# A change to a kernel

A Trainium2 kernel in Tile. Each change is traced through the code before it is run; then its result is given, and at the end why.

## The inputs

From the reference program:

~~~python
D_MODEL = 2048
BATCH = 1
SEQ = 256
DEPTH = 2
DEC_BATCH = 8
DEC_SEQ = 4
PAST_LEN = 2048
PAGE_SIZE = 128
S5_WIDTH = D_MODEL // 2
CONV_WIDTH = D_MODEL - S5_WIDTH
S5_GROUP_CH = 16
S5_GROUPS = S5_WIDTH // S5_GROUP_CH
S5_STATE = 64
IN_COLS = S5_WIDTH + 2 * CONV_WIDTH
CONV_K = 31
D_FF = (11 * D_MODEL) // 4
FFN_K = 3
PE_DIM = 256
LN_EPS = 1e-5
DT_MIN = 1e-3
DT_MAX = 1e-1
ALPHA = (2.0 * DEPTH) ** 0.25
BETA = (8.0 * DEPTH) ** -0.25
kernel_name = "hymba_s5_conformer_convffn_deepnorm_step"
~~~

The reference program's inputs, by name, type and shape:

~~~text
x_prompt: float32 [1, 256, 2048]
x_sample: float32 [8, 4, 2048]
state_s5_re: float32 [2, 8, 64, 64]
state_s5_im: float32 [2, 8, 64, 64]
cache_conv: float32 [2, 8, 30, 1024]
cache_ffn_conv: float32 [2, 8, 2, 11264]
p_prompt: float32 [2, 1, 256, 256]
p_sample: float32 [2, 8, 4, 256]
w_in: float32 [2, 2048, 3072]
s5_lam_re: float32 [2, 64, 64]
s5_lam_im: float32 [2, 64, 64]
s5_log_dt: float32 [2, 64]
s5_b_re: float32 [2, 64, 64, 16]
s5_b_im: float32 [2, 64, 64, 16]
s5_c_re: float32 [2, 64, 16, 64]
s5_c_im: float32 [2, 64, 16, 64]
s5_d: float32 [2, 64, 16]
s5_w_glu: float32 [2, 1024, 1024]
conv_w: float32 [2, 31, 1024]
conv_b: float32 [2, 1024]
conv_ln_g: float32 [2, 1024]
conv_ln_b: float32 [2, 1024]
w_out: float32 [2, 2048, 2048]
ln1_g: float32 [2, 2048]
ln1_b: float32 [2, 2048]
ffn_w_up: float32 [2, 2048, 11264]
ffn_conv_w: float32 [2, 3, 11264]
ffn_conv_b: float32 [2, 11264]
ffn_w_down: float32 [2, 5632, 2048]
ln2_g: float32 [2, 2048]
ln2_b: float32 [2, 2048]
pe_w: float32 [2, 256, 2048]
pe_w_gate: float32 [2, 2048, 2048]
ln3_g: float32 [2, 2048]
ln3_b: float32 [2, 2048]
~~~

## The kernel

This version passes the check below. Parts that the changes do not touch are left out, as marked.

~~~python
from contextlib import ExitStack
import concourse.bass as bass
import concourse.tile as tile
from concourse import mybir
from concourse.masks import make_identity
F32 = mybir.dt.float32
F32R = mybir.dt.float32r
I32 = mybir.dt.int32
AF = mybir.ActivationFunctionType
OP = mybir.AluOpType
P = 128
DM = 2048
KD = DM // P
SEQ = 256
NB = 8
NT = 4
TOK = SEQ + NB * NT
DEPTH = 2
GROUPS = 64
ST = 64
CIN = 16
NPAIR = GROUPS // 2
S5C = 8
CVC = 8
CK = 31
FF = 44
FH = (15, 15, 14)
PEK = 2
EPS = 1e-5
ALPHA = (2.0 * DEPTH) ** 0.25
CW = 30 + SEQ + 1
CS = CK - 1 + NT + 1
CBW = CW + NB * CS
STW = CBW - 3
EW = 2 + SEQ + NB * 6
TG = TOK // 3
STEP = 4
NCH = TOK // STEP
UB = 8
SB = 8
SPLIT_AHEAD = 2
RAW_BUFS = 4
SUB_BUFS = 5
LO_BUFS = 4
RATE = (0.45, 0.45)
SETUP_RATE = 0.6
BANK = 1400.0
TICK = 2
U_LAG = 4000.0
BACK_LAG = 4000.0
LOAD_LAG = 4000.0
PS_LAG = 1500.0
PJ_LAG = 2500.0
W1 = 8
LOOK = 1
EV_GAP = 8
NATIVE = 8
U4_CUT = (4,12)
PRM = {}
_o = 0
for _n, _w in (("ln1_g", 16), ("ln1_b", 16), ("ln2_g", 16), ("ln2_b", 16),
               ("conv_b", 8), ("conv_ln_g", 8), ("conv_ln_b", 8), ("s5_d", 8),
               ("ffn_conv_w0", 88), ("ffn_conv_w1", 88), ("ffn_conv_w2", 88), ("ffn_conv_b", 88)):
    PRM[_n] = _o
    _o += _w
NPRM = _o
NMIX = PRM["ffn_conv_w0"]
EPARTS = ((0, 1, 2), (3, 4, 5, 6), (7,), (8, 9, 10), (11, 12, 13, 14), (15,))
def _order(mat, ms, ks, g):
    ms, ks = list(ms), list(ks)
    out = [(mat, k, m) for k in ks for m in ms[:g]]
    for m in ms[g:]:
        out += [(mat, k, m) for k in ks]
    return out
def layer_phases():
    ph = [("u0", _order("w_in", range(4), range(KD), 4))]
    for j in range(CVC):
        ph.append((f"p{j}", _order("w_in", [8 + j, 16 + j], range(KD), 0)))
        if j == 4:
            ph.append(("u1", _order("w_in", [4, 5], range(KD), 0)))
    ph.append(("u2", _order("w_in", [6], range(KD), 0)))
    ph.append(("u4", _order("w_in", [7], range(KD), 0)))
    ph.append(("oc", _order("w_out", range(KD), range(8, 16), 4)))
    ph.append(("g", _order("s5_w_glu", range(8), range(8), 4)))
    ph.append(("os", _order("w_out", range(KD), range(8), 4)))
    for z, ms in enumerate(EPARTS[:3]):
# ... lines 87 to 101 left out
PHASES = layer_phases()
NBLK = sum(len(b) for _, b in PHASES)
NUNIT = NBLK // UB
assert NUNIT * UB == NBLK
class Meter:
    def __init__(self, core, eng):
        self.core, self.eng = core, eng
    def __getattr__(self, name):
        f = getattr(self.eng, name)
        def call(out, *args, **kw):
            n = 1
            for d in out.shape[1:]:
                n *= d
            self.core.dve_t += 70.0 + n / 0.96
            return f(out, *args, **kw)
        return call
class Pair:
    def __init__(self, *t):
        self.t = t
    def __getitem__(self, ix):
        return self.t[ix[1]]
class Core:
    def __init__(self, tc, a, ctx):
        self.tc, self.nc, self.a, self.ctx = tc, tc.nc, a, ctx
        self.V = Meter(self, tc.nc.vector)
        self.pe_t = self.pe_l = self.dve_t = 0.0
        self.scan = None
        self.rate = SETUP_RATE
        self.bg = []
        self.late, self.timed = [], []
# ... lines 132 to 140 left out
    def stream_dma(self, upto):
        upto = min(upto, self.nblk // UB - 1)
        while self.next_dma <= upto:
            u = self.next_dma
            t = self.wp.tile([P, UB * P], F32, tag="wraw", name="wraw", bufs=RAW_BUFS)
            self.nc.sync.dma_start(t, self.a["wts"][u])
            self.raw[u] = t
            self.next_dma += 1
    def stream_hi(self, upto):
        upto = min(upto, self.nblk // SB - 1)
        while self.next_hi <= upto:
# ... lines 152 to 159 left out
            hi = self.wp.tile([P, SB * P], F32R, tag="whi", name="whi", bufs=SUB_BUFS)
# ... lines 161 to 163 left out
    def stream_lo(self, upto):
        upto = min(upto, self.nblk // SB - 1)
        while self.next_lo <= upto:
# ... lines 167 to 171 left out
            lo = self.wp.tile([P, SB * P], F32R, tag="wlo", name="wlo", bufs=LO_BUFS)
# ... lines 173 to 176 left out
    def next_block(self):
# ... lines 178 to 188 left out
        return [w[:, o * P:(o + 1) * P] for w in self.sub[s]]
    def start(self, gen, rate):
        b = [gen, rate, 0.0]
        self.bg.append(b)
        return b
    def defer(self, n, fn):
        self.late.append([n, fn])
    def at(self, ns, fn):
        self.timed.append((self.pe_t + ns, fn))
    def run_timed(self, force=False):
        for x in list(self.timed):
            if force or x[0] <= self.pe_t:
                self.timed.remove(x)
                x[1]()
    def flush(self):
        while self.late:
            self.late.pop(0)[1]()
    def tick(self):
        for x in self.late:
            x[0] -= 1
        while self.late and self.late[0][0] <= 0:
            self.late.pop(0)[1]()
        self.run_timed()
        if self.scan:
            self.scan[2] = min(self.scan[2] + self.rate * (self.pe_t - self.pe_l), BANK)
            while self.scan and self.scan[2] > 0 and self.step(self.scan):
                pass
        self.pe_l = self.pe_t
        for b in list(self.bg):
            if b is self.scan:
                continue
            b[2] = min(b[2] + b[1], 2 * b[1])
            while b[2] > 0 and self.step(b):
                pass
    def step(self, b):
# ... lines 224 to 226 left out
        except StopIteration:
            if b in self.bg:
                self.bg.remove(b)
            if b is self.scan:
                self.scan = None
            return False
        if cost is None:
            return False
        b[2] -= self.dve_t - t if b is self.scan else cost
        return True
    def finish(self, b):
        while b in self.bg:
            self.step(b)
            self.run_timed(True)
    def both(self, main, side):
        on = [main, side]
        while on:
            for g in list(on):
                try:
                    x = next(g)
                except StopIteration:
                    on.remove(g)
                    break
                if x is not None:
                    yield x
                    break
            else:
                yield None
    def pipeline(self, n, stages):
        last = max(d for d, _ in stages)
        for t in range(n + last):
            for d, f in stages:
                if 0 <= t - d < n:
                    f(t - d)
            if t >= last:
                yield
    def lazy(self, gen):
        self.lz, self.lz_n = gen, 0
    def need(self, k):
        while self.lz is not None and self.lz_n <= k + LOOK:
            try:
                next(self.lz)
                self.lz_n += 1
            except StopIteration:
                self.lz = None
    def acc_tile(self):
        while self.evq and self.evq[0][0] <= self.acc_n - 5:
            self.evict()
        self.acc_n += 1
        return self.ps.tile([P, 512], F32, tag="acc", name="acc", bufs=5)
    def evict(self):
        self.evq.pop(0)[1]()
        self.ev_pos = self.pos
    def sums(self, blocks):
        tot = {}
        for _, k, m in blocks:
            tot[m] = tot.get(m, 0) + 1
        return tot, {m: 0 for m in tot}, {}
    def run(self, blocks, xs, evac, sums=None, wide=False):
        nc = self.nc
        tot, seen, accs = sums or self.sums(blocks)
        for _, k, m in blocks:
            w = self.next_block()
            if m not in accs:
                if wide and len(accs) == 4:
                    accs[m] = (1 << 30, self.ps.tile([P, 512], F32, tag="one", name="acc5", bufs=1))
# ... lines 293 to 298 left out
            if len(w) == 1:
                self.pe_t += 485.0
                nc.tensor.matmul(out, w[0], self.x32[k], start=first, stop=last)
            else:
                xh, xl = xs(k)
                self.pe_t += 369.0
                nc.tensor.matmul(out, w[0], xh, start=first, stop=False)
                nc.tensor.matmul(out, w[0], xl, start=False, stop=False)
                nc.tensor.matmul(out, w[1], xh, start=False, stop=last)
            seen[m] += 1
            if last:
                a, t = accs.pop(m)
                self.evq.append((a, lambda m=m, t=t: evac(m, t[:, :TOK])))
            if self.evq and self.pos - self.ev_pos >= EV_GAP:
                self.evict()
        while self.evq:
            self.evict()
    def ln_begin(self, n):
        return {"n": n, "i": 0}
    def ln_tile(self, tag, bufs=1):
        return self.lp.tile([P, TOK], F32, tag=tag, name=tag, bufs=bufs)
    def ln_banks(self, st, n):
        if st["n"] != DM:
            return [self.acc_tile() for _ in range(n)]
        t = self.ps.tile([P, 2, 512], F32, tag="two", name="lnp", bufs=1)
        return [t[:, i] for i in range(n)]
    def ln_acc(self, st, v, last=False):
        nc = self.nc
        i = st["i"]
        st["i"] += 1
        if i == 0:
            def mean():
                cps = self.ln_banks(st, 1)[0]
                nc.tensor.matmul(cps[:, :TOK], self.ones_1, v, start=True, stop=True)
                st["c"], st["s1"], st["s2"] = self.ln_tile("ln_c"), self.ln_tile("ln_s1"), self.ln_tile("ln_s2")
                nc.scalar.activation(st["c"], cps[:, :TOK], AF.Copy, scale=1.0 / P)
                st["v0"] = v
            def first():
                self.V.tensor_tensor(v, v, st["c"], OP.subtract)
                nc.scalar.activation(st["s2"], v, AF.Square)
# ... lines 339 to 341 left out
        def shift():
            if not (last and st.get("pre")):
                self.V.tensor_tensor(v, v, st["c"], OP.subtract)
            st["q"] = self.ln_tile("ln_q", 1)
            nc.scalar.activation(st["q"], v, AF.Square)
        def add():
            if last:
                st["tail"] = (v, st["q"])
                return
            self.V.tensor_tensor(st["s1"], st["v0"] if i == 1 else st["s1"], v, OP.add)
            self.V.tensor_tensor(st["s2"], st["s2"], st["q"], OP.add)
        self.defer(1, shift)
        self.defer(2, add)
    def ln_pre(self, st, v, scale=1.0):
        def pre():
            st["pre"] = True
            self.V.scalar_tensor_tensor(v, v, scale, st["c"], op0=OP.mult, op1=OP.subtract)
        self.defer(3, pre)
    def ln_finish(self, st, fill=None, keep=False):
        nc = self.nc
        fill = fill or (lambda i: None)
        V = self.V
        full, col = self.ones_d, self.ones_d[:, 0:1]
# ... lines 365 to 368 left out
        for k, ss in enumerate(((st["s1"], st["s2"]), tail)):
# ... lines 370 to 373 left out
            if k == 0:
                fill(0)
        nc.tensor.matmul(b1[:, :TOK], full, st["s1"], start=True, stop=False)
        nc.tensor.matmul(b1[:, :TOK], full, tail[0], start=False, stop=True)
        fill(1)
        q, t, w = [self.lp.tile([TG, 3], F32, tag=f"ln_n{k}", name=f"ln_n{k}", bufs=1) for k in range(3)]
        e = self.lp.tile([TG, 6], F32, tag="ln_ne", name="ln_ne", bufs=1)
        yi = self.lp.tile([TG, 3], I32, tag="ln_ni", name="ln_ni", bufs=1)
# ... lines 382 to 396 left out
        dg = self.lp.tile([TG, 3, TG], F32, tag="ln_dg", name="ln_dg", bufs=1)
# ... lines 398 to 400 left out
        nc.tensor.matmul(b0[:, 8:8 + TOK], self.ones_1[:TG], dg.rearrange("p z t -> p (z t)"),
                         start=True, stop=True)
        st["md"], st["r"] = b1[:, :TOK], b0[:, 8:8 + TOK]
        if keep:
# ... lines 405 to 408 left out
    def ln_sub(self, st, v):
        nc = self.nc
        self.V.tensor_tensor(v, v, st["md"], OP.subtract)
    def ln_scale(self, st, v):
        t = self.ln_tile("ln_d", 2)
        self.V.tensor_tensor(t, v, st["r"], OP.mult)
        return t
    def split_hi(self, k, src, scale=1.0):
        self.nc.scalar.activation(self.xh[k], src, AF.Copy, scale=scale)
    def split_lo(self, k, src, scale=1.0):
        if scale == 1.0:
            self.V.tensor_tensor(self.xl[k], src, self.xh[k].bitcast(F32), OP.subtract)
        else:
            self.V.scalar_tensor_tensor(self.xl[k], src, scale, self.xh[k].bitcast(F32),
                                                op0=OP.mult, op1=OP.subtract)
    def split_x(self, k, src, scale=1.0):
        self.split_hi(k, src, scale)
        self.split_lo(k, src, scale)
    def xs(self, k):
        self.need(k)
        return self.xh[k], self.xl[k]
    def prm(self, name, i):
        if name in ("ln3_g", "ln3_b"):
            return self.ln3[:, self.layer, int(name == "ln3_b"), i:i + 1]
        o = PRM[name] + i
        if o >= NMIX:
            return self.parf[:, o - NMIX:o - NMIX + 1]
        return self.par[:, o:o + 1]
    def ln_layer(self, st, which, fill=None):
# ... lines 438 to 440 left out
        def norm(m):
            t = self.ln_scale(st, self.x32[m])
            g, b = gb[m]
            nc.scalar.activation(self.xh[m], t, AF.Identity, bias=b, scale=g)
            nc.scalar.activation(self.x32[m], t, AF.Identity, bias=b, scale=g)
        def low(m):
            self.V.tensor_tensor(self.xl[m], self.x32[m], self.xh[m].bitcast(F32), OP.subtract)
        self.lazy(self.pipeline(KD, ((0, lambda m: self.ln_sub(st, self.x32[m])), (1, norm), (3, low))))
        self.need(-LOOK)
        if fill:
            fill(2)
    def setup(self, mp):
        nc, a = self.nc, self.a
        C = DEPTH * NPAIR
        V = self.V
# ... lines 456 to 458 left out
        def tl(w=C):
            k = -(-w // C)
            while used[0] + k > room[0][1]:
                room.pop(0)
                used[0] = 0
            o = used[0] * C
            used[0] += k
            return room[0][0][:, o:o + w]
        par = tl(3 * C)
        nc.gpsimd.dma_start(par, a["s5par"])
        lr, li, ld = par[:, 0:C], par[:, C:2 * C], par[:, 2 * C:3 * C]
        dt, x1, th, em1, s1 = tl(), tl(), tl(), tl(), tl()
        MG = 12582912.0
        def exp_parts(x, y, n, r, acc, si):
            V.tensor_scalar(y, x, -87.0, 88.0, op0=OP.max, op1=OP.min)
            V.tensor_scalar(n, y, 1.4426950408889634, MG, op0=OP.mult, op1=OP.add)
            V.tensor_scalar(n, n, -MG, None, op0=OP.add)
            V.scalar_tensor_tensor(r, n, -0.693145751953125, y, op0=OP.mult, op1=OP.add)
            V.scalar_tensor_tensor(r, n, -1.4286068203094172e-06, r, op0=OP.mult, op1=OP.add)
            V.tensor_scalar(acc, r, 1.0 / 40320.0, None, op0=OP.mult)
            for f in (5040.0, 720.0, 120.0, 24.0, 6.0, 2.0, 1.0):
                V.scalar_tensor_tensor(acc, acc, 1.0 / f, r, op0=OP.add, op1=OP.mult)
            V.tensor_scalar(si.bitcast(I32), n, 127.0, 8388608.0, op0=OP.add, op1=OP.mult)
            return acc, si
# ... lines 483 to 491 left out
        thr = mp.tile([P, C], F32R, tag="yw", name="thr", bufs=1)
# ... lines 493 to 508 left out
        yield None
        nc.scalar.activation(sn, f, AF.Sin, scale=6.283185307179586)
        nc.scalar.activation(sh, f, AF.Sin, scale=3.141592653589793)
        yield None
        p, s = exp_parts(x1, *w)
# ... lines 514 to 547 left out
        def cmul(o, x, y, n):
            w = [u[:, :n] for u in u1]
            y = [v.rearrange("p (k c) -> p k c", k=1).to_broadcast([P, n, C]) for v in y]
            V.tensor_tensor(w[0], x[0], y[0], OP.mult)
            V.tensor_tensor(w[1], x[1], y[1], OP.mult)
            V.tensor_tensor(o[0], w[0], w[1], OP.subtract)
            V.tensor_tensor(w[0], x[0], y[1], OP.mult)
            V.tensor_tensor(w[1], x[1], y[0], OP.mult)
            V.tensor_tensor(o[1], w[0], w[1], OP.add)
# ... lines 557 to 564 left out
        tp = self.ps.tile([P, 512], F32, tag="one", name="tp", bufs=1)
        for s in range(4):
            for i in range(2):
                for g in range(2):
                    h = slice(g * ST, (g + 1) * ST)
                    lhs = self.q[h, i] if s == 3 else qs[i][h, 2 - s]
                    o = (2 * s + i) * ST
                    nc.tensor.matmul(tp[h, o:o + ST], lhs, self.ident[h, h], start=True, stop=True,
                                     tile_position=(g * ST, g * ST))
        self.pe_t += 1700.0
        yield from self.wait(1500.0)
        qt = tl(4 * P)
        V.tensor_copy(qt, tp)
        nc.gpsimd.dma_start(self.qd, qt)
    def wait(self, ns):
        t = self.pe_t + ns
        for _ in range(40):
            if self.pe_t >= t:
                return
            yield None
    def until(self, t):
        yield from self.wait(t - self.pe_t)
    def stack_tile(self, mp):
        return mp.tile([P, 4, STW], F32, tag="stack", name="stack", bufs=1)
    def s5(self, l, mp):
        nc, a = self.nc, self.a
        V, G = self.V, nc.gpsimd
        N4 = 4 * NCH
        def once(n, shp):
            return mp.tile(shp, F32, name=n, tag=n, bufs=1)
        fin = once("fin", [P, NPAIR, 2, 9])
        h0 = once("h0", [P, NPAIR, 2, NB])
        self.sm = {"e": once("em", [P, 4, 2, P]), "o": once("om", [P, 4, 2, P])}
        em, om = self.sm["e"], self.sm["o"]
        tm = once("tm", [P, 4, P])
        pw = once("pw", [P, 4, 2, 5, CIN])
        bs = once("bsm", [P, 4, 2, 2, CIN])
        kp = once("kp", [P, 7, 2, CIN])
        H = once("hin", [P, 2, 4, NCH])
        d0 = once("sd0", [P, 2, 4, NCH])
        nc.gpsimd.dma_start(h0, a["h0"][l])
        if l == 0:
            self.rate = SETUP_RATE
            yield from self.setup(mp)
        G.memset(om, 0.0)
        G.memset(bs, 0.0)
        G.memset(kp[:, 0:3], 0.0)
        G.memset(H[:, :, :, 0:1], 0.0)
        def cols(c):
            return slice(l * NPAIR + 4 * c, l * NPAIR + 4 * c + 4)
        def work(shp):
            n = 1
            for d in shp[1:]:
                n *= d
            t = mp.tile([P, 2 * N4], F32, tag="sw", name="sw", bufs=4)[:, :n]
            if len(shp) == 3:
                return t.rearrange("p (a b) -> p a b", b=shp[2])
            return t.rearrange("p (a b c) -> p a b c", b=shp[2], c=shp[3])
        def initial():
            hw = mp.tile([P, NPAIR, NB], F32, name="hw", tag="yw")
            shp = [P, NPAIR, NB]
            sl = slice(l * NPAIR, (l + 1) * NPAIR)
            ar, ai = [self.aP[:, i, 3, sl].rearrange("p (c o) -> p c o", o=1).to_broadcast(shp) for i in range(2)]
            fr, fi = fin[:, :, 0, 1:], fin[:, :, 1, 1:]
            G.tensor_tensor(fr, h0[:, :, 0], ar, OP.mult)
            G.tensor_tensor(hw, h0[:, :, 1], ai, OP.mult)
            G.tensor_tensor(fr, fr, hw, OP.subtract)
            G.tensor_tensor(fi, h0[:, :, 1], ar, OP.mult)
            G.tensor_tensor(hw, h0[:, :, 0], ai, OP.mult)
            G.tensor_tensor(fi, fi, hw, OP.add)
        def load_e(c, eng):
            bt = mp.tile([P, 4, 2, ST], F32, name="sbt", tag="sbt", bufs=1)
            eng.dma_start(bt, a["s5b"][l, c])
            qb = mp.tile([P, 4, 2, ST], F32, name="sqb", tag="sqb", bufs=1)
            for s in range(4):
                for g in range(2):
                    r0 = g * 2 * NPAIR + l * NPAIR + 4 * c
                    w = self.qd[r0:r0 + 4, s * P:(s + 1) * P]
                    src = bass.AP(tensor=w.tensor, offset=w.offset, ap=[[0, CIN], [4 * P, 4], [1, P]])
                    o = 32 * s + CIN * g
                    eng.dma_start(qb[o:o + CIN].rearrange("p q i s -> p q (i s)"), src)
            return bt, qb
        def load_o(c, eng):
            cc = mp.tile([P, 4, 2, CIN], F32, name="scc", tag="scc", bufs=1)
            eng.dma_start(cc, a["s5c"][l][:, 4 * c:4 * c + 4])
            bc = mp.tile([P, 4, 2, CIN], F32, name="sbc", tag="sbc", bufs=1)
            eng.dma_start(bc, a["s5bs"][l][:, 4 * c:4 * c + 4])
            return cc, bc
        def load_u(c):
            us = mp.tile([P, 4, NCH], F32, name="ust", tag="ust", bufs=2)
            d = self.u_d[c][0].rearrange("(q c) s n -> c q s n", q=4)
            for s in range(4):
                nc.sync.dma_start(us[32 * s:32 * s + 32], d[:, :, s])
            return us
        def make_e(bt, qb):
# ... lines 660 to 666 left out
            yield 1.0
            mf = m.rearrange("p q i s -> p (q i) s")
            ef = em.rearrange("p q i m -> p (q i) m")
            for g in range(2):
                nc.scalar.activation(ef[:, :, g * ST:(g + 1) * ST], mf, AF.Copy, scale=self.mask2[:, g:g + 1])
        def make_o(c, cc, bc):
            sl = cols(c)
            shp = [P, 4, 4, 2 * CIN]
            m1, m2 = work(shp), work(shp)
            cb = cc.rearrange("p q i o -> p q (i o)").rearrange("p q (k w) -> p q k w", k=1).to_broadcast(shp)
            ap = [self.aP[:, i, :, sl].rearrange("p k q -> p q k").rearrange("p q (k o) -> p q k o", o=1)
                  .to_broadcast(shp) for i in range(2)]
            V.tensor_tensor(m1, cb, ap[0], OP.mult)
            V.tensor_tensor(m2, cb, ap[1], OP.mult)
            yield 1.0
            V.tensor_tensor(pw[:, :, 0, 1:5], m1[:, :, :, :CIN], m2[:, :, :, CIN:], OP.subtract)
            V.scalar_tensor_tensor(pw[:, :, 1, 1:5], m1[:, :, :, CIN:], -1.0, m2[:, :, :, :CIN],
                                   op0=OP.mult, op1=OP.subtract)
            nc.scalar.activation(pw[:, :, 0, 0], cc[:, :, 0], AF.Copy)
            nc.scalar.activation(pw[:, :, 1, 0], cc[:, :, 1], AF.Copy, scale=-1.0)
            yield 1.0
            shp = [P, 4, 2 * CIN]
            s1, s2 = work(shp), work(shp)
            bb = bc.rearrange("p q i o -> p q (i o)")
            qq = [self.q[:, i, sl].rearrange("p (q o) -> p q o", o=1).to_broadcast(shp) for i in range(2)]
            V.tensor_tensor(s1, bb, qq[0], OP.mult)
            V.tensor_tensor(s2, bb, qq[1], OP.mult)
            for g in range(2):
                h = slice(g * ST, (g + 1) * ST)
                V.tensor_tensor(bs[h, :, 0, g], s1[h, :, :CIN], s2[h, :, CIN:], OP.subtract)
                V.tensor_tensor(bs[h, :, 1, g], s1[h, :, CIN:], s2[h, :, :CIN], OP.add)
            yield 1.0
            yield from self.wait(PJ_LAG)
            kps = self.ps.tile([P, 512], F32, tag="one", name="kps", bufs=1)
            self.pe_t += 400.0
            for i in range(2):
                for q in range(4):
                    nc.tensor.matmul(kps[32 * q:32 * q + 32, :4 * CIN], bs[:, q, i].rearrange("p g c -> p (g c)"),
                                     pw[:, q, i, 0:4].rearrange("p k o -> p (k o)"), start=(i == 0), stop=(i == 1),
                                     tile_position=(0, 32 * q))
            kv = kps[:, :4 * CIN].rearrange("p (k o) -> p k o", o=CIN)
            for g in range(2):
                nc.scalar.activation(kp[:, 3:7, g], kv, AF.Copy, scale=self.mask2[:, g:g + 1])
            yield None
            k0 = kp[:, 3].rearrange("p g o -> p (g o)")
            V.scalar_tensor_tensor(k0, self.eye, self.prm("s5_d", c), k0, op0=OP.mult, op1=OP.add)
            kd = self.dp.tile([P, 7 * 2 * CIN], F32, tag="k_d", name="k_d", bufs=2)
            G.dma_start(kd, kp.rearrange("p k g o -> p (k g o)"))
            while state["p"] < c - 1:
                yield None
            of = om.rearrange("p q i (r g o) -> p (q i) r g o", g=2, o=CIN)
            pf = pw.rearrange("p q i k o -> p (q i) k o")
            for g in range(2):
                h = slice(g * ST, (g + 1) * ST)
                nc.scalar.activation(of[h, :, :, g], pf[h, :, 1:5], AF.Copy)
            kw = kd.rearrange("(q c) w -> c q w", q=4)
            def back():
                for s in range(4):
                    nc.sync.dma_start(tm[32 * s:32 * s + 32], kw[:, :, (3 - s) * 32:(3 - s) * 32 + P])
                state["o"] = c
            self.at(BACK_LAG, back)
        def tables(c):
            tb = mp.tile([P, 2, N4], I32, tag="stb", name="stb", bufs=1)
            shp = [P, 4, NCH]
            f = self.fint[:, cols(c)].rearrange("p (q o) -> p q o", o=1).to_broadcast(shp)
            n = self.tix.rearrange("p (o n) -> p o n", o=1).to_broadcast(shp)
            tv = tb.rearrange("p k (q n) -> p k q n", n=NCH)
            G.tensor_tensor(tv[:, 1], n, f, OP.mult)
            G.tensor_tensor(tb[:, 0], tb[:, 1], self.quart.to_broadcast([P, N4]), OP.add)
            m = self.mag[:, cols(c)].rearrange("p (q o) -> p q o", o=1).to_broadcast(shp)
            k = self.keep.rearrange("p (o n) -> p o n", o=1).to_broadcast(shp)
            for i in range(2):
                G.tensor_tensor(d0[:, i], k, m, OP.mult)
            f = tb.bitcast(F32)
            nc.scalar.activation(f, tb, AF.Sin, scale=6.283185307179586 / 4294967296.0)
            return f
        def inject(us):
            v = self.ps.tile([P, 2, 512], F32, tag="two", name="bu", bufs=1)
            self.pe_t += 1100.0
            for q in range(4):
                for i in range(2):
                    nc.tensor.matmul(v[:, i, q * NCH:(q + 1) * NCH], em[:, q, i], us[:, q], start=True, stop=True)
            return v
        def scan(c, v, tb):
            G.tensor_copy(H[:, 0, :, SEQ // STEP:], h0[:, 4 * c:4 * c + 4, 0])
            G.tensor_copy(H[:, 1, :, SEQ // STEP:], h0[:, 4 * c:4 * c + 4, 1])
            shp = [P, 2, N4]
            cosb, sinb = [tb[:, k:k + 1].to_broadcast(shp) for k in range(2)]
            A, B = work(shp), work(shp)
            V.tensor_tensor(A, v[:, :, :N4], cosb, OP.mult)
            V.tensor_tensor(B, v[:, :, :N4], sinb, OP.mult)
            yield 1.0
            V.tensor_tensor(A[:, 0], A[:, 0], B[:, 1], OP.add)
            V.tensor_tensor(A[:, 1], A[:, 1], B[:, 0], OP.subtract)
            yield 1.0
            Af = A.rearrange("p r t -> p (r t)")
            V.tensor_tensor_scan(Af, d0.rearrange("p r q n -> p (r q n)"), Af, 0.0, OP.mult, OP.add)
            yield 1.0
            V.tensor_tensor(B, A, cosb, OP.mult)
            yield 1.0
            V.tensor_tensor(A, A, sinb, OP.mult)
            yield 1.0
            Av, Bv = [t.rearrange("p r (q n) -> p r q n", n=NCH) for t in (A, B)]
            e = SEQ // STEP
            V.tensor_tensor(H[:, 0, :, 1:e], Bv[:, 0, :, 0:e - 1], Av[:, 1, :, 0:e - 1], OP.subtract)
            V.tensor_tensor(H[:, 1, :, 1:e], Av[:, 0, :, 0:e - 1], Bv[:, 1, :, 0:e - 1], OP.add)
            yield 1.0
            def final():
                f = fin[:, 4 * c:4 * c + 4]
                G.tensor_tensor(f[:, :, 0, 0:1], Bv[:, 0, :, e - 1:e], Av[:, 1, :, e - 1:e], OP.subtract)
                G.tensor_tensor(f[:, :, 1, 0:1], Av[:, 0, :, e - 1:e], Bv[:, 1, :, e - 1:e], OP.add)
                for i in range(2):
                    G.tensor_tensor(f[:, :, i, 1:], f[:, :, i, 1:], Bv[:, i, :, e:], OP.add)
            return final
        def project(c, us):
            y = self.ps.tile([P, 512], F32, tag="one", name="y", bufs=1)
            self.pe_t += 1600.0
            for q in range(4):
                o = y[:, q * NCH:(q + 1) * NCH]
                nc.tensor.matmul(o, tm[:, q], us[:, q], start=True, stop=False)
                nc.tensor.matmul(o, om[:, q, 0], H[:, 0, q], start=False, stop=False)
                nc.tensor.matmul(o, om[:, q, 1], H[:, 1, q], start=False, stop=True)
            return y
        def gelu(c, y):
            y5 = mp.tile([P, N4], F32, tag="y5", name="y5", bufs=1)
            w = mp.tile([P, N4], F32, tag="yw", name="yw", bufs=1)
            nc.scalar.activation(w, y[:, :N4], AF.Square)
            nc.scalar.activation(y5, y[:, :N4], AF.Copy)
            nc.scalar.activation(w, w, AF.Identity, bias=1.0, scale=0.044715)
            yield from self.wait(1500.0)
            V.tensor_tensor(w, w, y5, OP.mult)
            nc.scalar.activation(w, w, AF.Tanh, scale=0.7978845608028654)
            yield from self.wait(1000.0)
            V.scalar_tensor_tensor(w, w, 1.0, y5, op0=OP.add, op1=OP.mult)
            d = self.dp.tile([P, 4, NCH], F32, tag="y_d", name="y_d", bufs=2)
            G.dma_start(d, w.rearrange("p (q n) -> p q n", n=NCH))
            dv = d.rearrange("(r c) q n -> c r q n", r=4)
            u = self.u32[c].rearrange("p (r n) -> p r n", r=4)
            def back():
                for q in range(4):
                    nc.sync.dma_start(u[32 * q:32 * q + 32], dv[:, :, q])
                self.gdone.append((c, self.pe_t + LOAD_LAG))
            self.at(BACK_LAG, back)
        state = {"i": -1, "p": -1, "e": -1, "o": -1}
        def prep():
            go = load_o(0, G)
            ge = load_e(0, G)
            if l == 0:
                yield from self.wait(4000.0)
            for c in range(S5C):
                while state["i"] < c - 1:
                    yield None
                yield from make_e(*ge)
                state["e"] = c
                if c + 1 < S5C:
                    self.at(2000.0, lambda: nxt.append(load_e(c + 1, nc.sync)))
                yield from make_o(c, *go)
                if c + 1 < S5C:
                    go = load_o(c + 1, nc.sync)
                    while not nxt:
                        yield None
                    ge = nxt.pop()
                    yield from self.wait(3000.0)
            self.rate = RATE[l]
        def main():
            us = {}
            initial()
            tb = tables(0)
            for c in range(S5C):
                if c not in us:
                    while c not in self.u_d:
                        yield None
                    yield from self.until(self.u_d[c][1])
                    us[c] = load_u(c)
                    yield from self.wait(LOAD_LAG)
                while state["e"] < c:
                    yield None
                self.rate = RATE[l]
                v = inject(us[c])
                state["i"] = c
                if c + 1 in self.u_d and self.u_d[c + 1][1] <= self.pe_t:
                    us[c + 1] = load_u(c + 1)
                yield from self.wait(PS_LAG)
                final = yield from scan(c, v, tb)
                if c + 1 < S5C:
                    tb = tables(c + 1)
                yield from self.wait(PJ_LAG)
                final()
                while state["o"] < c:
                    yield None
                y = project(c, us.pop(c))
                state["p"] = c
                yield from self.wait(PS_LAG)
                yield from gelu(c, y)
        nxt = []
        yield from self.both(main(), prep())
        nc.gpsimd.dma_start(a["fin"][l], fin)
    def mixer(self, l, ph):
        nc, a = self.nc, self.a
        V = self.V
        with self.tc.tile_pool(name="mx", bufs=1) as mp:
            self.u32 = [mp.tile([P, TOK], F32, name=f"u32_{c}", tag=f"u32_{c}") for c in range(S5C)]
            cvo = [mp.tile([P, TOK], F32, name=f"cvo_{c}", tag=f"cvo_{c}") for c in range(CVC)]
            self.u_d, self.gdone = {}, []
            scan = self.scan = self.start(self.s5(l, mp), 0.0)
            def ev_u(m, acc):
                t = mp.tile([P, STEP, NCH], F32, tag="cvt", name="ut", bufs=3)
                nc.scalar.activation(t, acc.rearrange("p (n s) -> p s n", s=STEP), AF.Copy)
                d = self.dp.tile([P, STEP, NCH], F32, tag=f"u_d{m}", name=f"u_d{m}", bufs=1)
                nc.gpsimd.dma_start(d, t)
                self.u_d[m] = (d, self.pe_t + U_LAG)
            self.run(ph["u0"], self.xs, ev_u)
            cst = self.ln_begin(CVC * P)
            stacks, cbuf = {}, {}
            def stack(j):
                cb = cbuf.pop(j)
                d = self.dp.tile([P, CBW], F32, tag="cb_d", name="cb_d", bufs=2)
                nc.gpsimd.dma_start(d, cb)
                cw = mp.tile([P, 4, 8, 32], F32, tag="cw", name="cw", bufs=1)
                nc.gpsimd.dma_start(cw, a["convw"][l, j])
                out = self.stack_tile(mp)
                for s in range(4):
                    nc.gpsimd.dma_start(out[32 * s:32 * s + 32], d[:, s:s + STW].rearrange("(b c) w -> c b w", b=4))
                nc.gpsimd.dma_start(a["convo"][l, j], cb)
                stacks[j] = (out, cw)
            def window(t, b, off):
                w = t[:, b, off:off + (NB - 1) * CS + NT]
                return bass.AP(tensor=w.tensor, offset=w.offset, ap=[list(w.ap[0]), [CS, NB], [1, NT]])
            def conv(j):
                st, cw = stacks.pop(j)
                o = self.acc_tile()
                for k in range(8):
                    self.tick()
                    self.pe_t += 640.0
                    for b in range(4):
                        nc.tensor.matmul(o[32 * b:32 * b + 32, :SEQ], cw[:, b, k], st[:, b, 4 * k:4 * k + SEQ],
                                         start=(k == 0), stop=False, tile_position=(0, 32 * b))
                    for b in range(4):
                        nc.tensor.matmul(o[32 * b:32 * b + 32, SEQ:TOK], cw[:, b, k], window(st, b, CW + 4 * k),
                                         start=False, stop=(k == 7), tile_position=(0, 32 * b))
                nc.scalar.activation(cvo[j], o[:, :TOK], AF.Identity, bias=self.prm("conv_b", j))
                self.ln_acc(cst, cvo[j], j == CVC - 1)
            for j in range(CVC):
                cb = mp.tile([P, CBW], F32, tag="cbuf", name="cbuf", bufs=1)
                nc.gpsimd.dma_start(cb, a["convi"][l, j])
                cbuf[j] = cb
                part = {}
                def ev(m, acc):
                    t = mp.tile([P, TOK], F32, tag="cvt", name="cvt", bufs=3)
# ... lines 916 to 921 left out
                    def glu():
                        V.scalar_tensor_tensor(cb[:, 30:30 + SEQ], t[:, :SEQ], 1.0, v[:, :SEQ],
                                               op0=OP.add, op1=OP.mult)
                        new = cb[:, CW:].rearrange("p (b t) -> p b t", t=CS)[:, :, CK - 1:CK - 1 + NT]
                        V.scalar_tensor_tensor(new, t[:, SEQ:].rearrange("p (b t) -> p b t", t=NT), 1.0,
                                               v[:, SEQ:].rearrange("p (b t) -> p b t", t=NT),
                                               op0=OP.add, op1=OP.mult)
# ... lines 929 to 940 left out
            def fill(z):
                if cut[z] < cut[z + 1]:
                    self.run(ph["u4"][cut[z]:cut[z + 1]], self.xs, ev_u, sums)
            fill(0)
            self.flush()
            self.ln_finish(cst, lambda z: z and fill(z), keep=True)
            th = {}
            def c_norm(j):
                t = self.ln_scale(cst, cvo[j])
                nc.scalar.activation(cvo[j], t, AF.Identity, bias=self.prm("conv_ln_b", j),
                                     scale=self.prm("conv_ln_g", j))
                nc.scalar.activation(t, cvo[j], AF.Tanh, scale=0.5)
                th[j] = t
            def c_silu(j):
                V.scalar_tensor_tensor(cvo[j], th.pop(j), 1.0, cvo[j], op0=OP.add, op1=OP.mult)
                self.split_hi(j, cvo[j], 0.5)
            self.lazy(self.pipeline(CVC, ((0, lambda j: self.ln_sub(cst, cvo[j])), (1, c_norm), (2, c_silu),
                                          (3, lambda j: self.split_lo(j, cvo[j], 0.5)))))
            def ev_oc(m, acc):
                V.scalar_tensor_tensor(self.x32[m], self.x32[m], ALPHA, acc, op0=OP.mult, op1=OP.add)
                if m >= 4:
                    split_g()
            def split_g(force=False):
                while self.gdone and (force or self.gdone[0][1] <= self.pe_t):
                    c = self.gdone.pop(0)[0]
                    self.split_x(8 + c, self.u32[c])
                    gsplit.add(c)
            def xs_g(k):
                split_g()
                while k not in gsplit:
                    self.step(scan)
                    self.run_timed(True)
                    split_g(True)
                return self.xs(8 + k)
            gsplit = set()
            self.need(-LOOK)
            fill(2)
            self.run(ph["oc"], lambda k: self.xs(k - 8), ev_oc)
            def ev_g(m, acc):
                t = mp.tile([P, TOK], F32, tag="cvt", name="gt", bufs=3)
                nc.scalar.activation(t, acc, AF.Tanh, scale=0.25)
                w = mp.tile([P, TOK], F32, tag="cvt", name="gt", bufs=3)
                V.scalar_tensor_tensor(w.rearrange("p (n s) -> p s n", s=STEP),
                                       t.rearrange("p (s n) -> p s n", s=STEP), 1.0,
                                       self.u32[m].rearrange("p (s n) -> p s n", s=STEP), op0=OP.add, op1=OP.mult)
                self.split_x(m, w, 0.25)
# ... lines 987 to 990 left out
            def ev_os(m, acc):
                V.tensor_tensor(self.x32[m], self.x32[m], acc, OP.add)
                self.ln_acc(st, self.x32[m], m == KD - 1)
                if m == 6:
                    self.ln_pre(st, self.x32[KD - 1])
            self.run(ph["os"], self.xs, ev_os)
        return st
    def load_p(self, l, mp):
        nc = self.nc
        self.phi = self.pp.tile([P, PEK, TOK], F32R, name="phi", tag="phi", bufs=1)
        self.plo = self.pp.tile([P, PEK, TOK], F32R, name="plo", tag="plo", bufs=1)
        p32 = mp.tile([P, PEK, TOK], F32, name="p32", tag="sw", bufs=4)
        nc.sync.dma_start(p32, self.a["pt"][l])
        nc.scalar.activation(self.phi, p32, AF.Copy)
        self.V.tensor_tensor(self.plo, p32, self.phi.bitcast(F32), OP.subtract)
    def embed_part(self, ph, z, e):
        self.run(ph[f"e{z}"], lambda k: (self.phi[:, k], self.plo[:, k]),
                 lambda m, acc: self.nc.scalar.activation(e[m % 8], acc, AF.Copy, scale=0.5))
    def ffn(self, l, ph, st, e8):
        nc, a = self.nc, self.a
        V = self.V
        with self.tc.tile_pool(name="ff", bufs=1) as fp:
            self.parf = fp.tile([P, NPRM - NMIX], F32, name="parf", tag="parf")
            nc.sync.dma_start(self.parf, a["prm"][l][:, NMIX:])
            NH = 2 * max(FH)
            ring = [fp.tile([P, EW], F32, name=f"fe{i}", tag=f"fe{i}") for i in range(3)]
            for t in ring:
                nc.gpsimd.memset(t[:, 0:2], 0.0)
            nh = max(FH)
            hh = [fp.tile([P, TOK], F32R, name=f"hh{i}", tag=f"hh{i}") for i in range(nh)]
            hl = [fp.tile([P, TOK], F32R, name=f"hl{i}", tag=f"hl{i}") for i in range(nh)]
            cnt = [0]
            half = {}
            def samp(t, o, n):
                return t[:, o:o + NB * 6].rearrange("p (b x) -> p b x", x=6)[:, :, :n]
            def ev_up(m, acc):
# ... lines 1027 to 1030 left out
                es = e[:, 2 + SEQ:].rearrange("p (b x) -> p b x", x=6)
                nc.gpsimd.tensor_copy(es[:, :, 0:2], cache[:, z])
                nc.scalar.activation(e[:, 2:2 + SEQ], acc[:, :SEQ], AF.Copy)
                nc.scalar.activation(es[:, :, 2:6], acc[:, SEQ:].rearrange("p (b t) -> p b t", t=NT), AF.Copy)
                o = fp.tile([P, EW], F32, tag="fo", name="fo", bufs=3)
# ... lines 1036 to 1040 left out
                V.scalar_tensor_tensor(o[:, :w], e[:, 0:EW - 2], self.prm("ffn_conv_w0", m), o[:, :w],
                                       op0=OP.mult, op1=OP.add)
                nc.gpsimd.tensor_copy(stage[:, z, :, 0], e[:, SEQ:EW:6])
                nc.gpsimd.tensor_copy(stage[:, z, :, 1], e[:, SEQ + 1:EW:6])
                if m < FF:
                    half[j] = o
                    return
                g = half.pop(j)
                th = fp.tile([P, EW], F32, tag="fth", name="fth", bufs=3)
# ... lines 1050 to 1057 left out
                V.scalar_tensor_tensor(hl[i], h, 0.5, hh[i].bitcast(F32), op0=OP.mult, op1=OP.subtract)
            self.ln_layer(st, 1, lambda z: self.embed_part(ph, z, e8))
            st = self.ln_begin(DM)
            def ev_d0(m, acc):
                V.scalar_tensor_tensor(self.x32[m], self.x32[m], ALPHA, acc, op0=OP.mult, op1=OP.add)
            def ev_dn(m, acc):
                V.tensor_tensor(self.x32[m], self.x32[m], acc, OP.add)
                if last:
                    self.ln_acc(st, self.x32[m], m == KD - 1)
                    if m == 6:
                        self.ln_pre(st, self.x32[KD - 1])
            j0 = 0
            for h, n in enumerate(FH):
                last = h == len(FH) - 1
                cache = fp.tile([P, NH, NB, 2], F32, name="fcache", tag="fcache")
                nc.sync.dma_start(cache[:, :2 * n], a["ffni"][l][:, j0:j0 + n].rearrange("p j g b t -> p (j g) b t"))
                stage = fp.tile([P, NH, 9, 2], F32, name="fstage", tag="fstage")
                self.run(ph[f"up{h}"], self.xs, ev_up, wide=True)
                nc.gpsimd.dma_start(a["ffno"][l][:, j0:j0 + n].rearrange("p j g b t -> p (j g) b t"), stage[:, :2 * n])
                self.run(ph[f"dn{h}"], lambda k: (hh[k - j0], hl[k - j0]), ev_d0 if h == 0 else ev_dn)
                j0 += n
        return st
    def samp4(self, t):
        w = t[:, SEQ + 2:SEQ + 2 + (NB - 1) * 6 + NT]
        return bass.AP(tensor=w.tensor, offset=w.offset, ap=[list(w.ap[0]), [6, NB], [1, NT]])
    def embed(self, l, ph, st, e8):
        nc, a = self.nc, self.a
        V = self.V
        with self.tc.tile_pool(name="pg", bufs=1) as ep:
            e = e8 + [ep.tile([P, TOK], F32, name=f"e{m}", tag=f"e{m}") for m in range(8, KD)]
            self.ln_layer(st, 2, lambda z: self.embed_part(ph, 3 + z, e[8:]))
            st3 = self.ln_begin(DM)
            def ev(m, acc):
                t = ep.tile([P, TOK], F32, tag="et", name="et", bufs=2)
                nc.scalar.activation(t, acc, AF.Tanh, scale=0.5)
                V.scalar_tensor_tensor(t, t, 1.0, e[m], op0=OP.add, op1=OP.mult)
                V.scalar_tensor_tensor(self.x32[m], self.x32[m], 1.0 if m == KD - 1 else ALPHA, t,
                                       op0=OP.mult, op1=OP.add)
                self.ln_acc(st3, self.x32[m], m == KD - 1)
                if m == 6:
                    self.ln_pre(st3, self.x32[KD - 1], ALPHA)
            self.run(ph["pg"], self.xs, ev, wide=True)
        if l + 1 < DEPTH:
            self.ln_layer(st3, 3)
            return
        self.ln_finish(st3)
        def out(m):
            t = self.ln_scale(st3, self.x32[m])
            nc.scalar.activation(self.x32[m], t, AF.Identity, bias=self.prm("ln3_b", m), scale=self.prm("ln3_g", m))
            nc.sync.dma_start(a["y"][m], self.x32[m])
        for _ in self.pipeline(KD, ((0, lambda m: self.ln_sub(st3, self.x32[m])), (1, out))):
            pass
    def build(self):
        nc, tc, a = self.nc, self.tc, self.a
        ctx = self.ctx
        self.pp = ctx.enter_context(tc.tile_pool(name="pp", bufs=1))
        self.wp = ctx.enter_context(tc.tile_pool(name="wp", bufs=1))
        self.lp = ctx.enter_context(tc.tile_pool(name="lp", bufs=1))
        self.ps = ctx.enter_context(tc.tile_pool(name="ps", bufs=1, space=bass.MemoryType.PSUM))
        self.dp = ctx.enter_context(tc.tile_pool(name="dp", bufs=1, space=bass.MemoryType.DRAM))
        pp = self.pp
        self.x32 = [pp.tile([P, TOK], F32, name=f"x32_{k}") for k in range(KD)]
        self.xh = [pp.tile([P, TOK], F32R, name=f"xh_{k}") for k in range(KD)]
        self.xl = [pp.tile([P, TOK], F32R, name=f"xl_{k}") for k in range(KD)]
        self.ones_d = pp.tile([P, P], F32, name="ones_d")
        self.ones_1 = pp.tile([P, P], F32, name="ones_1")
        self.ident = pp.tile([P, P], F32, name="ident")
        self.quart = pp.tile([P, 1], I32, name="quart")
        self.tix = pp.tile([P, NCH], I32, name="tix")
        self.keep = pp.tile([P, NCH], F32, name="keep")
        self.eye = pp.tile([P, 32], F32, name="eye")
        for k in range(KD):
            nc.sync.dma_start(self.x32[k], a["xt"][k])
            if k % 2 and k < 2 * RAW_BUFS:
                self.stream_dma(k // 2)
        nc.vector.memset(self.ones_d, 1.0 / DM)
        nc.vector.memset(self.ones_1, 1.0)
        warm = self.lp.tile([P, 1], F32, tag="warm", name="warm", bufs=1)
        nc.scalar.activation(warm, self.ones_1[:, 0:1], AF.Silu)
        make_identity(nc, self.ident)
        nc.gpsimd.memset(self.quart, 1 << 30)
        e = SEQ // STEP
        nc.gpsimd.iota(self.tix[:, :e], pattern=[[STEP, e]], base=0, channel_multiplier=0)
        nc.gpsimd.memset(self.tix[:, e:], 0)
        nc.gpsimd.memset(self.keep, 0.0)
        nc.gpsimd.memset(self.keep[:, 1:e], 1.0)
        nc.gpsimd.tensor_tensor(self.eye, self.ident[:, 0:32], self.ident[:, 32:64], OP.add)
        for k in (64, 96):
            nc.gpsimd.tensor_tensor(self.eye, self.eye, self.ident[:, k:k + 32], OP.add)
        self.lazy(self.pipeline(KD, ((0, lambda k: self.split_hi(k, self.x32[k])),
                                     (1, lambda k: self.split_lo(k, self.x32[k])))))
        self.ln3 = pp.tile([P, DEPTH, 2, KD], F32, name="ln3")
        nc.sync.dma_start(self.ln3, a["ln3"])
        self.mask2 = pp.tile([P, 2], F32, name="mask2")
        nc.sync.dma_start(self.mask2, a["mask2"])
        C = DEPTH * NPAIR
        self.mag = pp.tile([P, C], F32, name="mag")
        self.aP = pp.tile([P, 2, 4, C], F32, name="aP")
        self.q = pp.tile([P, 2, C], F32, name="q")
        self.fint = pp.tile([P, C], I32, name="fint")
        self.qd = self.dp.tile([P, 4 * P], F32, name="q_d")
        ph = dict(PHASES)
        for l in range(DEPTH):
            self.layer = l
            self.par = pp.tile([P, NMIX], F32, name="par", tag="par", bufs=1)
            nc.sync.dma_start(self.par, a["prm"][l][:, :NMIX])
            st = self.mixer(l, ph)
            with tc.tile_pool(name="e8", bufs=1) as ep:
                e8 = [ep.tile([P, TOK], F32, name=f"e{m}", tag=f"e{m}") for m in range(8)]
# ... lines 1167 to 1169 left out
def hybrid_kernel(tc, a):
    with tc.manual_schedule(), ExitStack() as ctx:
        Core(tc, a, ctx).build()
# ... lines 1173 to 1187 left out
    def feat(xp, xs):
        x = np.concatenate([xp.reshape(SEQ, -1), xs.reshape(NB * NT, -1)], 0)
        return np.ascontiguousarray(x.T)
# ... lines 1191 to 1195 left out
        def put(name, v):
            v = v.reshape(-1, P).T
            prm[l, :, PRM[name]:PRM[name] + v.shape[1]] = v
# ... lines 1199 to 1205 left out
    def st(v):
        return v.reshape(DEPTH, NPAIR, 2, ST).transpose(2, 3, 0, 1).reshape(P, DEPTH * NPAIR)
# ... lines 1208 to 1212 left out
    def by_state(names, order):
        v = np.stack([f[n].transpose(order).reshape(DEPTH, NPAIR, 2, ST, CIN) for n in names], 2)
        return v.transpose(0, 3, 4, 1, 2, 5).reshape(DEPTH, P, NPAIR, 2, CIN)
# ... lines 1216 to 1237 left out
OUTS = {
# ... lines 1239 to 1257 left out
def kernel(**inputs):
    import concourse.bacc as _bacc
    from concourse.bass_utils import run_bass_kernel_spmd as _run
    nc = _bacc.Bacc("TRN2", target_bir_lowering=False, num_devices=1)
    packed = _pack(inputs)
    arrays, a = {}, {}
    for name, v in packed.items():
        arrays[f"in_{name}_dram"] = v
        a[name] = nc.dram_tensor(f"in_{name}_dram", v.shape, F32, kind="ExternalInput").ap()
    for i, (name, shape) in enumerate(OUTS.items()):
        a[name] = nc.dram_tensor(f"out_{i}_dram", shape, F32, kind="ExternalOutput").ap()
# ... lines 1269 to 1273 left out
~~~

## The check

Each version is built for the chip and then run in the instruction-level simulator with its race detector on. The run must end, and the outputs must be finite and agree with the reference within bounds. A version can fail by a data race, a semaphore race, a deadlock, NaN or inf, wrong values, a read of memory that it has not written, or a refusal by the build. The simulator fills memory that was never written with NaN and refuses most reads of bytes that still belong to an earlier tile. Tile gives a tile its slot at its first write; tiles of one tag take their slots in the order in which the code first writes them, while other ready work may be reordered; a deadlock over slots is found when the kernel is built.

## Change 1, to the kernel above

~~~diff
--- before.py
+++ after.py
@@ -47,10 +47,11 @@
 BANK = 1400.0
 TICK = 2
 U_LAG = 4000.0
-BACK_LAG = 4000.0
+BACK_LAG = 5000.0
 LOAD_LAG = 4000.0
 PS_LAG = 1500.0
-PJ_LAG = 2500.0
+PJ_LAG = 4500.0
+Q_LAG = 3000.0
 W1 = 8
 LOOK = 1
 EV_GAP = 8
@@ -603,13 +604,6 @@
         H = once("hin", [P, 2, 4, NCH])
         d0 = once("sd0", [P, 2, 4, NCH])
         nc.gpsimd.dma_start(h0, a["h0"][l])
-        if l == 0:
-            self.rate = SETUP_RATE
-            yield from self.setup(mp)
-        G.memset(om, 0.0)
-        G.memset(bs, 0.0)
-        G.memset(kp[:, 0:3], 0.0)
-        G.memset(H[:, :, :, 0:1], 0.0)
         def cols(c):
             return slice(l * NPAIR + 4 * c, l * NPAIR + 4 * c + 4)
         def work(shp):
@@ -738,11 +732,11 @@
             for i in range(2):
                 G.tensor_tensor(d0[:, i], k, m, OP.mult)
             f = tb.bitcast(F32)
-            nc.scalar.activation(f, tb, AF.Sin, scale=6.283185307179586 / 4294967296.0)
+            self.at(2500.0, lambda: nc.scalar.activation(f, tb, AF.Sin, scale=6.283185307179586 / 4294967296.0))
             return f
         def inject(us):
             v = self.ps.tile([P, 2, 512], F32, tag="two", name="bu", bufs=1)
-            self.pe_t += 1100.0
+            self.pe_t += 1670.0
             for q in range(4):
                 for i in range(2):
                     nc.tensor.matmul(v[:, i, q * NCH:(q + 1) * NCH], em[:, q, i], us[:, q], start=True, stop=True)
@@ -780,7 +774,7 @@
             return final
         def project(c, us):
             y = self.ps.tile([P, 512], F32, tag="one", name="y", bufs=1)
-            self.pe_t += 1600.0
+            self.pe_t += 2520.0
             for q in range(4):
                 o = y[:, q * NCH:(q + 1) * NCH]
                 nc.tensor.matmul(o, tm[:, q], us[:, q], start=True, stop=False)
@@ -809,10 +803,11 @@
             self.at(BACK_LAG, back)
         state = {"i": -1, "p": -1, "e": -1, "o": -1}
         def prep():
-            go = load_o(0, G)
-            ge = load_e(0, G)
             if l == 0:
-                yield from self.wait(4000.0)
+                yield from self.wait(Q_LAG)
+            ge = load_e(0, nc.sync)
+            yield from self.wait(LOAD_LAG)
+            go = go0
             for c in range(S5C):
                 while state["i"] < c - 1:
                     yield None
@@ -859,6 +854,14 @@
                 yield from self.wait(PS_LAG)
                 yield from gelu(c, y)
         nxt = []
+        G.memset(bs, 0.0)
+        G.memset(kp[:, 0:3], 0.0)
+        G.memset(H[:, :, :, 0:1], 0.0)
+        go0 = load_o(0, nc.gpsimd)
+        if l == 0:
+            self.rate = SETUP_RATE
+            yield from self.setup(mp)
+        G.memset(om, 0.0)
         yield from self.both(main(), prep())
         nc.gpsimd.dma_start(a["fin"][l], fin)
     def mixer(self, l, ph):
~~~

### Trace

1. The hunks, in order.
 - Constants: `BACK_LAG` 4000→5000, `PJ_LAG` 2500→4500, new `Q_LAG` 3000. They move only the trace points of deferred or waiting code.
 - `s5` head: `setup` and four memsets (`om`, `bs`, `kp`, `H`) leave this place.
 - `tables`: the in-place Sin on tag `stb` goes into `self.at(2500.0, ...)`.
 - `inject`: estimate 1100→1670, PSUM tag `two`.
 - `project`: estimate 1600→2520, PSUM tag `one`.
 - `prep`: `load_e(0, nc.sync)` after a wait, and `go = go0`; tags `sbt`, `sqb`.
 - `s5` tail: memsets of `bs`, `kp`, `H`, then `go0 = load_o(0, nc.gpsimd)` (tags `scc`, `sbc`), `setup`, memset of `om`, `both`.

2. Names. `prep` is a generator, and its body runs first inside `self.both(main(), prep())`. `go0` is assigned in `s5` before that line, so the closure finds it. `G`, `nxt`, `state` and `Q_LAG` are all bound by then. `load_o` is defined above the tail, and its operands `cc` and `bc` are plain DMA destinations in SBUF. No name is missing.

3. Could a memset moved before `setup` be overwritten by it? `setup(mp)` receives only `mp` and `self`. Its scratch list `room` is built in left-out lines. `self.sm` exposes only `em` and `om`; `bs`, `kp` and `H` are locals of `s5` with tags of their own and one buffer each. `G.memset(om, 0.0)` still stands after `setup`, so if `om` is scratch its zeros are put back. `em` needs no zeros, because the two activations over `ef[:, :, g * ST:(g + 1) * ST]` with g = 0, 1 cover all 128 columns. The construction of `room` is not printed, so this closes only as far as the visible references go.

4. Who writes the zeros later read? `kp[:, 0:3]` is memset and `kp[:, 3:7]` is written by the masked copies. `bs` off-diagonal blocks are memset and the diagonal is written by `make_o`. `H[..., 0:1]` is memset, 1..63 come from `scan` (e = 64), and 64..71 from the two G copies. NCH = 288/4 = 72, so every column has a writer before `project`.

5. `load_e(0, nc.sync)` reads `self.qd`, written by `nc.gpsimd.dma_start(self.qd, qt)` at the end of `setup`. Is a DMA on another queue ordered after that write? The Trainium skill's DMA page says a queue does not order a read after a write and only the completion semaphore does, so even the old placement on the Pool queue needed a wait. `qd` is a tile of pool `dp` and `setup` is traced before `prep`, so the framework has a read-after-write dependency on it. The hand-made AP keeps `w.tensor` and `w.offset`, so it still names that tile. At l = 1 the same bytes are long written. The sync queue may stall weight loads behind that wait, but `qd` depends only on work traced earlier, so no cycle starts there.

6. The deferred Sin: what does the lambda capture? `f` is first the `fint` view, then `f = tb.bitcast(F32)`. The lambda reads the local at call time, and the last value is the bitcast. `tb` is local to the call. The operands are those of the old direct call.

7. Is the Sin traced before `scan` reads `tb`? If not, `A = v * cosb` would read raw integers.
 - First trip: `tables(0)` at pe_t = T queues T + 2500. `main` then waits for `u_d[0]`, calls `load_u`, and runs `wait(LOAD_LAG)` = 4000, then after `inject` `wait(PS_LAG)` = 1500. `tick` calls `self.run_timed()` before stepping the scan, so a tick at pe_t ≥ T + 2500 emits the Sin first.
 - Middle trip, c = 3: `tables(4)` at T, `wait(4500)`, `project` adding 2520, waits of 1500, 1500 and 1000, `inject(4)` adding 1670, `wait(1500)`, then `scan(4)`. Several ticks lie in between.
 - Last: `tables(7)` follows `scan(6)`; c = 7 queues none.

8. Can pe_t jump inside one step so that `wait` ends without a tick? `inject` raises pe_t by 1670 inside a step, but the `wait(PS_LAG)` behind it measures from the raised value and must yield None. `step` then returns False unless the side yields a cost, and the next tick runs `run_timed` before the scan.
 `wait` gives up after 40 resumptions. Some can be spent by side yields of 1.0, but only a handful per chunk. Convolution trips add 640 each and weight blocks 369 or 485, so 2500 needs few ticks.

9. Forced paths: `finish` does `self.step(b)` then `self.run_timed(True)`, and `xs_g` does the same pair. After `tables(c+1)` the generator suspends in `wait(PJ_LAG)`, so the Sin is forced directly after that step. This closes the stale-table question on both paths.

10. Tag `stb` has one buffer. Tile c+1 is first written by `G.tensor_tensor(tv[:, 1], ...)` after all of `scan(c)` is traced, and the Sin of c precedes that scan by step 7. The old tile therefore has no late accessor.

11. Longer `BACK_LAG`. `y_d` is declared with `bufs=2`: d(c) is read by `back` 5000 later, and d(c+2) is written two chunks on, each chunk holding at least 4500 + 1500 + 1500 + 1500 + 1000 of waits. `k_d` likewise: `while state["o"] < c` makes `project(c)` wait for back(c), and `make_o` stops on `state["p"]`. Forced paths fire `back` at once.

12. Tag `sw`, four buffers: A and B now stay live 4500 until `final()`. Meanwhile the side takes m1, m2 and then s1, s2. The last reads of m1 and m2 (the `pw` writes) are traced before s1, so two slots return and the count is 4. After that `make_o` takes none and parks before `om`. The next `make_e` needs `state["i"]`, which comes after `final`. `make_e`'s own tiles are partly left out.

13. Tag `one`, one buffer: `y` lives from `project` until `gelu`, at least 1500 on, and `kps` of the next chunk comes after the side's own `wait(PJ_LAG)`. Can `kps` be traced between? Main has priority in `both`, so the side may finish its DVE steps after the scan and land there. Then `kps` waits for the slot of `y`, while `gelu`'s reads of `y` depend on `project` only. With first writes in code order and ready work reorderable, those reads can go first. Under a strictly fixed ACT order, `kp`'s read of `kps` ahead of `gelu`'s would be a cycle. Both waits share `PJ_LAG`, so their relative start is kept, but the `y` window grows by 920 from `project`. A residual possibility of deadlock remains.

14. Tag `two`: `v` lives from `inject` to `scan`. `lnp` takes the tag only for n = DM, and the convolution norm uses `acc_tile`. No new overlap comes from 1670.

15. Weighing: no certain fault was found. The riskiest new access is `scan`'s read of `tb`, closed by `self.run_timed()` ahead of the stepping in `tick` and by `run_timed(True)` after a forced step. The leftover doubts are the slot order of `kps` against `y`, then the hidden `room`. The forecast is a pass, with deadlock as the next candidate.

Verdict before the run: it passes the check (chance of passing: 75 in 100).

### Result

The version deadlocked.

~~~text
DeadlockException: Deadlock detected!
Tile kps_2684 (needed by I-2685, InstMatmult from kernel.py::698) is waiting for a slot of tag 'one' of pool 'ps' (bufs=1); all of that tag's slots are held by y_2664.
Tile wraw_2731 (needed by I-2732, InstDMACopy from kernel.py::147) is waiting for a slot of tag 'wraw' (without tag= or offset=, a tile's tag is its name) of pool 'wp' (bufs=4); all of that tag's slots are held by wraw_2453, wraw_2487, wraw_2520, wraw_2658.
If the tiles on a line above must be live at the same time, raise bufs= for their tag or give some of them another tag.
  line 1272, in kernel: with tile.TileContext(nc) as tc:
~~~

## Trying a fix

Step 13 found this: `kps_2684` needs the single slot of tag `one`, held by `y_2664`, because `kps` is traced between `project` and `gelu`'s reads. This repair keeps it outside that window; banks 5 + 1 + 2 fill PSUM, so a flag must order them.

~~~diff
--- before.py
+++ after.py
@@ -692,4 +692,6 @@
             yield 1.0
             yield from self.wait(PJ_LAG)
+            while state["y"] < state["p"]:
+                yield None
             kps = self.ps.tile([P, 512], F32, tag="one", name="kps", bufs=1)
             self.pe_t += 400.0
@@ -787,4 +789,5 @@
             nc.scalar.activation(w, y[:, :N4], AF.Square)
             nc.scalar.activation(y5, y[:, :N4], AF.Copy)
+            state["y"] = c
             nc.scalar.activation(w, w, AF.Identity, bias=1.0, scale=0.044715)
             yield from self.wait(1500.0)
@@ -802,5 +805,5 @@
                 self.gdone.append((c, self.pe_t + LOAD_LAG))
             self.at(BACK_LAG, back)
-        state = {"i": -1, "p": -1, "e": -1, "o": -1}
+        state = {"i": -1, "p": -1, "e": -1, "o": -1, "y": -1}
         def prep():
             if l == 0:
~~~

`project` sets `p` and `gelu` sets `y` after its last read of the bank, so `kps` is traced only when no `y` is unread. The reads of `kps` follow without a yield, so the reverse overlap is absent. `main` reaches those reads without needing the side, so the guard cannot lock. The `wraw` wait is taken as a consequence. The remaining risk is another hidden slot conflict from the later trace points. Chance of passing: 85 in 100.

The patched version passed the check.

The run bears out that the deadlock goes once `kps` is no longer traced while a `y` is unread; the patched version was not run on a chip. The patch cures the fault for the check. It gives up tracing `kps` during that wait. "so a flag must order them" is too strong: tracing Square and Copy in the same step as `project` would also close the window. It is `main`, not `project`, that sets `p`, in the same step as the call, so the guard holds as argued. The three edits ran only together, so none is proven alone.

## Why change 1 failed

The deciding rule, from the setting: a tag's tiles are first written in code order, so with one buffer the holder's reads may not be ordered behind the waiter's users. That `gelu`'s reads stand behind the `kp` copies in ACT order is inferred from the code and `tc.manual_schedule()`. Before the change only estimated timings, and no condition, kept `kps` out of the window.

On a chip. The build stops while the instructions are being ordered, so no program exists and nothing reaches a chip.

The trace in hindsight. Step 13 found the pair and even the cycle, then reduced it to a residual possibility: "With first writes in code order and ready work reorderable, those reads can go first." That `gelu`'s reads could overtake the `kp` copies on ACT was assumed. `with tc.manual_schedule()` in `hybrid_kernel` was printed and spoke against relying on reordering.

Its comfort that "Both waits share `PJ_LAG`, so their relative start is kept" is also weak. The two waits start at different times, and `main` additionally waits on `state["o"]`. The step did note the growth of 920: measured from just before `project`, the stretch until `gelu` goes from 1600 + 1500 = 3100 to 2520 + 1500 = 4020.

No condition in `make_o` excluded this window, and the patched version passed once one did. The step should have ended as the leading fault, while step 15 named deadlock only as the runner-up. Which chunk met it first is not shown by the message.

To carry over. When a change alters lags or time estimates in interleaved generators whose tiles can fill a tag's buffers, check that the code itself, by a condition or by tracing the holder's write and reads in one step, and not a lag, keeps the waiting tile and its readers from being traced before the holder's reads. Do not count on the scheduler to move those reads forward under `manual_schedule()`.
